# A change to a kernel

A Trainium2 kernel in raw Bass. Each change is traced through the code before it is run; then its result is given, and at the end why.

## The inputs

From the reference program:

~~~python
D_MODEL = 1024
BATCH = 1
SEQ = 512
DEPTH = 2
N_A_LAYERS = DEPTH // 2
N_B_LAYERS = DEPTH - N_A_LAYERS
LRU_WIDTH = D_MODEL * 3 // 2
LRU_BLOCKS = 16
LRU_BLOCK_W = LRU_WIDTH // LRU_BLOCKS
CONV_WIDTH = 4
LRU_C = 8.0
N_Q_HEADS = 16
N_KV_HEADS = 2
GROUP = N_Q_HEADS // N_KV_HEADS
HEAD_DIM = 64
ATT_WIDTH = N_Q_HEADS * HEAD_DIM
WINDOW = 128
BLOCK = 128
EPS = 1e-6
DEPTH_2 = 1
GRID_W = 64
A_HEADS = D_MODEL // (2 * HEAD_DIM)
A_KV_HEADS = A_HEADS // 4
A_WINDOW = 128
A_BLOCK = 128
B_HEADS = D_MODEL // (2 * HEAD_DIM)
B_KH_MAX = 8
B_KW = 16
D_FF = 4 * D_MODEL
A_WIDTH = A_HEADS * HEAD_DIM
A_KV_WIDTH = A_KV_HEADS * HEAD_DIM
B_WIDTH = B_HEADS * HEAD_DIM
IN_WIDTH = A_WIDTH + 2 * A_KV_WIDTH + 3 * B_WIDTH + 2 * D_MODEL
_drawn_inputs = setup_inputs
def setup_inputs(seed=0):
    out = dict(first_inputs(seed))
    for name, value in second_inputs(seed + 1).items():
        if name != "x":
            out[name + "_2"] = value
    return out
def setup_inputs(seed=0):
    import zlib
    import numpy as np
    out = dict(_drawn_inputs(seed))
    spreads = {}
    factors = {'a_norm_g': 5.0,
     'a_gate_r_b': 8.0,
     'a_gate_i_b': 8.0,
     'kv_norm_g': 8.0,
     'k_norm_g': 8.0,
     'b_norm_g': 8.0,
     'q_norm_g': 8.0,
     'sinks': 27.527,
     'norm_mix_2': 8.0,
     'b_gate_2': 200.0,
     'sink_2': 8.0,
     'rpb_2': 43.338,
     'norm_mlp_2': 25.368,
     'norm_final_2': 22.863}
    for name, (base, spread) in spreads.items():
        noise = np.random.default_rng([zlib.crc32(name.encode()), seed]).standard_normal(out[name].shape)
        drawn = base * np.exp(spread * noise) if base else spread * noise
        out[name] = __import__('jax').numpy.asarray(drawn.astype(out[name].dtype))
    for name, factor in factors.items():
        out[name] = (out[name] * factor).astype(out[name].dtype)
    return out
~~~

## The kernel

This version passes the check below. Parts that the changes do not touch are left out, as marked.

~~~python
import concourse.bass as bass
from concourse import mybir
from contextlib import ExitStack
import numpy as np
F = mybir.dt.float32
R = mybir.dt.float32r
ACT = mybir.ActivationFunctionType
ALU = mybir.AluOpType
S = 512
D = 1024
KD = 8
LW = 1536
NBLK = 4
UT = 8
NRAW = 3
NHL = 4
KH = 4
ROUNDS = 4
# ... lines 19 to 21 left out
BW = 96
PIECE = [slice(32 * m, 32 * m + 32) for m in range(3)]
# ... lines 24 to 47 left out
REGION = {"P1": (0, 1), "P6": (0, 1), "P7": (0, 1), "P4": (0, 1), "P5": (2, 3), "P3": (2, 3), "P2": (4, 5)}
OPENS = ("P1", "P5", "P2")
FORM = {"P1": 0, "P4": 1, "P2": 2, "P5": 3, "P7": 4, "P6": 5, "P3": 6}
ADDS_TO = {"P1": "11", "P5": "22", "P6": "12", "P3": "12", "P7": "22", "P2": "11", "P4": "21"}
# ... lines 52 to 60 left out
class Stream:
    def __init__(self, e):
        self.e, self.had = e, {}
    def wait_ge(self, sem, value):
        if self.had.get(id(sem), 0) < value:
            self.had[id(sem)] = value
            self.e.wait_ge(sem, value)
# ... lines 68 to 79 left out
class Chunks:
    def __init__(self):
        self.tiles, self.of, self.bank, self.frees, self.evicted, self.before = [], [], {}, {}, {}, {}
        self.end, self.ring, self.at, self.n_dve, self.n_act, self.user = {}, 7, 0, 0, 0, {}
        self.at_cross = {}
        self.units, self.unit_of = [], []
        self.added, self.last_add = {}, {}
    def take(self, name):
        b = self.at % self.ring
        self.at = b + 1
        self.bank[name], self.before[name], self.user[b] = b, self.user.get(b), name
    def take_in(self, name, b):
        self.bank[name], self.before[name], self.user[b] = b, self.user.get(b), name
    def octet(self, o, x, y, z):
        for part, b in (("X", x), ("Y", y), ("Z", z)):
            self.take_in(("oc", o, part), b)
        for p in OCT:
            name = ("oc", o, p)
            self.bank[name] = self.bank["oc", o, OCT_BANK[p]]
            for i in range(4):
                self.tiles.append((name, i, i == 3))
            self.end[name] = len(self.tiles) - 1
            self.unit(("ring" if p in ("P1", "P2", "P4") else "sum", o, p), 4)
    def run(self, name, k0, k1, k):
        for i in range(k0, k1):
            self.tiles.append((name, i, i == k - 1))
# ... lines 106 to 110 left out
    def unit(self, kind, size):
        for first in range(len(self.unit_of), len(self.tiles), size):
            for s in range(size):
                self.unit_of.append((len(self.units), s))
            self.units.append((kind, first, first + size - 1))
    def downs(self, r):
        for p in REGION:
            for s in range(2):
                self.bank["dn", r, p, s] = REGION[p][s]
        for n, p in enumerate(PARTS):
            kk = PARTS[:n].count(p)
            if r == ROUNDS - 1 and n >= len(PARTS) - 2:
                break
            self.down_unit(r, p, kk, [(s, k) for s in range(2) for k in (2 * kk, 2 * kk + 1)])
            self.unit(("form", r, p, kk), 4)
        if r == ROUNDS - 1:
# ... lines 127 to 134 stand in the diff
            if k == 0:
                self.take_in(name, REGION[p][s])
            self.tiles.append((name, k, k == KH - 1))
            if k == KH - 1:
                self.end[name] = len(self.tiles) - 1
                self.n_dve += 1
                self.added[name] = self.last_add.get((ADDS_TO[p], s), 0)
                self.last_add[ADDS_TO[p], s] = self.n_dve
                self.frees[name] = ("dve", self.n_dve)
    def gates(self, g):
        names = [(kind, c) for c in range(3 * g, 3 * g + 3) for kind in ("gr", "gi")]
        for name in names:
            self.take(name)
            self.tiles.append((name, 0, True))
# ... lines 149 to 168 left out
    ch = Chunks()
# ... lines 170 to 199 left out
    ch.ring, ch.at = 3, 1
# ... lines 201 to 204 left out
    ch.ring = 2
    for c in range(4, 16):
        ch.one(("bq", c), KD)
    ch.ring = 3
    ch.group([("wb", j) for j in range(3)], KD, 4)
    ch.ring = 7
    for j in range(3, KD):
        ch.one(("wb", j), KD)
    ch.ring = 3
# ... lines 214 to 224 left out
    ch.ring, ch.side_user = 2, ch.user[2]
# ... lines 226 to 262 left out
def build(nc, xT, wst, woc, wcr, par, cst, nbias, msk, wdn, fin, out):
    ctx = ExitStack()
    with ctx:
        def sem(n):
            return ctx.enter_context(nc.semaphore(n))
# ... lines 268 to 271 left out
        ch = gemm_plan()
# ... lines 273 to 279 left out
        end = ch.end
# ... lines 281 to 283 left out
        stat = sb("stat", [128, 4, 8])
# ... lines 285 to 297 left out
        wh_t = sb("wh", [128, NHL, UT * 128], R)
        wl_t = sb("wl", [128, NHL, UT * 128], R)
        rstd = sb("rstd", [128, S])[:, :]
        sq = [sb(f"sq{i}", [128, S])[:, :] for i in range(2)]
        ssq = sb("ssq", [128, S])[:, :]
        xgh = sb("xgh", [128, KD, S], R)
        xgl = sb("xgl", [128, KD, S], R)
        bank = [ctx.enter_context(nc.psum_tensor(f"ps{i}", [128, 512], F))[:, :] for i in range(8)]
# ... lines 306 to 376 left out
        fh = sb("fh", [128, KH, 7, 256], R, ph)
        fl = sb("fl", [128, KH, 7, 256], R, ph)
        xtok = sb("xtok", [128, 4, D], F, ph)
# ... lines 380 to 395 left out
        raw_first = sem("raw_first")
        raw_in = [sem(f"raw_in{i}") for i in range(NRAW)]
        x_in = [sem(f"x_in{i}") for i in range(5)]
        par_in, cst_in, cst2_in = (sem(n) for n in ("par_in", "cst_in", "cst2_in"))
        bias_in = [sem(f"bias_in{i}") for i in range(4)]
        out_done = sem("out_done")
        b_in = {q: [sem(f"b{q}_in{i}") for i in range(2)] for q in (11, 12, 21, 22)}
        fin_in, piece_done = sem("fin_in"), sem("piece_done")
        cross_in = [sem(f"cross_in{i}") for i in range(2)]
        mask_in, pack_done, mask_done = sem("mask_in"), sem("pack_done"), sem("mask_done")
        warm_done, tile_done, nb_done = (sem(n) for n in ("warm_done", "tile_done", "nb_done"))
        hsum_done, swap_in = sem("hsum_done"), sem("swap_in")
        sums_in, hq_done, hl_done, nh_done, nl_done = (sem(n) for n in ("sums_in", "hq_done", "hl_done", "nh_done", "nl_done"))
        vturn_done, score_done, turn_done, prod_done = (sem(n) for n in ("vturn_done", "score_done", "turn_done", "prod_done"))
        hi_done, xh_done, kvh_done, sq_done, ln_done, rstd_done = (
            sem(n) for n in ("hi_done", "xh_done", "kvh_done", "sq_done", "ln_done", "rstd_done"))
        exp_lam, ci_done, xsh_done, th_done, gate_read, a_done, t_done, c_done, yh_done = (
            sem(n) for n in ("exp_lam", "ci_done", "xsh_done", "th_done", "gate_read", "a_done", "t_done",
                             "c_done", "yh_done"))
        hln_done, hrq_done, v_done, exp_done, es1_done, pta_done, o_done = (
            sem(n) for n in ("hln_done", "hrq_done", "v_done", "exp_done", "es1_done", "pta_done", "o_done"))
        rstd8_done, y2h_done, gt_done, mh_done, fsq_done, fh_done = (
# ... lines 418 to 425 stand in the diff
        conv_done = [sem(f"conv_done{i}") for i in range(2)]
        xsl_done, silu_done, ix_done, c2_done, scan_done, y_done = (
            sem(n) for n in ("xsl_done", "silu_done", "ix_done", "c2_done", "scan_done", "y_done"))
        qn_done, ke_done, bias_done, es0_done, es2_done, rd_done, ptd_done = (
            sem(n) for n in ("qn_done", "ke_done", "bias_done", "es0_done", "es2_done", "rd_done", "ptd_done"))
        silu2_done, y2_done, y2l_done, ka_done, qb_done, ol_done, mb_done, ml_done, fl_done = (
            sem(n) for n in ("silu2_done", "y2_done", "y2l_done", "ka_done", "qb_done", "ol_done", "mb_done",
                             "ml_done", "fl_done"))
        wt_in, wu_in, wt_sum, wu_sum, ww_done = (sem(n) for n in ("wt_in", "wu_in", "wt_sum", "wu_sum", "ww_done"))
        hz_done, fsum_done, tfh_done, tfl_dve, tfl_late = (sem(n) for n in ("hz_done", "fsum_done", "tfh_done", "tfl_dve", "tfl_late"))
        pbc_done, vc_done, oa_done, og_done, om_done = (sem(n) for n in ("pbc_done", "vc_done", "oa_done", "og_done", "om_done"))
        zero_in, u0_done, sum_done, b_done, yl_done, nrm_done = (
            sem(n) for n in ("zero_in", "u0_done", "sum_done", "b_done", "yl_done", "nrm_done"))
# ... lines 439 to 449 left out
        lo, hi = slice(0, 64), slice(64, 128)
# ... lines 451 to 453 left out
        first_parts = [slice(0, 384), slice(384, 1024)]
        def blk(n):
            return slice(n * 128, n * 128 + 128)
# ... lines 457 to 460 left out
        C_X = end["oc", 1, "P4"] + 1
# ... lines 462 to 464 left out
        UP_AT = [ch.units[form_no[r, "P1", 0] - 2 * KH][1] for r in range(ROUNDS)]
        DN_END = [end["dn", r, "P4", 1] + 1 for r in range(ROUNDS)]
        ev_at, last = {}, 0.0
# ... lines 468 to 475 left out
        def ev_no(name):
            return ch.frees[name][1]
        V_NO = {("v1",): 1, ("va",): 2, ("vt", 0): 3, ("vt", 1): 4, ("vt", 2): 5, ("vt", 3): 6}
        def wait_bank(q, name):
# ... lines 480 to 492 left out
            else:
                q.wait_ge(ev_done, ev_no(p))
        def unit_free(q, v):
            if v >= NHL:
                q.wait_ge(tile_done, ch.units[v - NHL][2] + 1)
# ... lines 498 to 502 left out
        def form_there(q, r, p, kk):
# ... lines 504 to 507 left out
            else:
                b, done = {"P5": (t14, t1_done), "P6": (b11, t2_done), "P7": (b12, t3_done), "P4": (t14, t4_done)}[p]
                q.wait_ge(done, n)
# ... lines 511 to 520 left out
        def form_split(q, form):
            q.wait_ge(tfh_done, FORMS_HIGH.index(form) + 1)
            if form in LOW_DVE:
                q.wait_ge(tfl_dve, LOW_DVE.index(form) + 1)
            else:
                q.wait_ge(tfl_late, LOW_LATE.index(form) + 1)
# ... lines 527 to 531 left out
        def form_no_(r, k, part):
            n = (2 * KH + 1) * r + 2 * k
            return n + ({"A11": 1, "A": 2, "S": 3} if k == KH - 1 else {"A11": 1, "A": 1, "S": 2})[part]
# ... lines 535 to 579 left out
        def plan_steps(kind):
# ... lines 581 to 583 left out
            for n in range(a, z + 3):
                done = [m for m in ((n - 4, n - 3) if paired else (n - 3,)) if a <= m and not (paired and n % 2)]
# ... lines 586 to 638 left out
        LOW_AFTER.update({oct_no[1, "P1"]: 3.3, oct_no[1, "P4"] + 1: 3.3})
        for u in range(5, 32):
            UNIT_AT[u] = ch.units[u][1] - (15.0, 18.0, 17.0, 17.0, 17.0, 23.0, 18.0, 15.0, 18.0, 17.0, 15.0, 15.0, 21.0, 17.0, 13.0, 15.0, 13.0, 15.0, 13.0, 13.0, 15.0, 15.0, 17.0, 18.0, 15.0, 15.0, 15.0)[u - 5]
            LOW_AFTER[u] = 2.25
        for u in range(len(UNIT_AT) + 1, n_units):
            if oct_no[0, "P1"] <= u < oct_no[1, "P4"] + 1 + NHL:
                UNIT_AT[u] = max(ch.units[u - NHL][2] + 2.0, UNIT_AT[u - 1] + 3.6)
            elif u < form_no[0, "P1", 0]:
                UNIT_AT[u] = max(ch.units[u][1] - 20.0, UNIT_AT[u - 1] + 5.0)
            else:
                late = {("P5", 1): 3.2, ("P4", 1): -1.5}.get(ch.units[u][0][2:], 0.0)
                UNIT_AT[u] = max(ch.units[u - NHL][2] + 2.0 + late, UNIT_AT[u - 1] + 3.2)
# ... lines 651 to 664 left out
            return bank[2 if i > 4 else TB[1] if i % 2 else PV]
        SUMS = {1: "wa", 2: "wb", 3: "wc"}
        def gate_tick(c):
            return end["gi", c] + (2.2, 4.2, 7.2)[c % 3]
        def root_tick(g):
            return gate_tick(3 * g + 2) + (5.5, 5.5, 4.0, 1.5)[g]
        def scan_tick(c):
            g, m = c // 3, c % 3
            return ev_at["silu", c + 3] + (0.3, 0.3, 0.3)[m] if g < 3 else root_tick(g) + 3.5 + 3.5 * m
        def y_tick(c):
# ... lines 675 to 680 stand in the diff
                q.wait_ge(fsum_done, ("M1", "T3", "M2", "T4").index(name) + 1)
            if name in ("T3", "M2"):
                q.wait_ge(tile_done, end["pa", 7] + 1)
            elif name != "T4":
                q.wait_ge(tile_done, end["z", 25] + 1)
            else:
                q.wait_ge(ol_done, 8)
        def row_done(q, n, half):
            p = {(1, 1): "P3", (1, 0): "P2", (0, 1): "P7", (0, 0): "P4"}[n // 2, half]
            q.wait_ge(ev_done, ev_no(("dn", FINAL, p, n % 2)))
        def row_tick(n, half):
            if half:
                return ev_at["dn", FINAL, "P3" if n > 1 else "P7", 1] + 1.2
            return ev_at["dn", FINAL, "P2" if n > 1 else "P4", n % 2] + 1.0
# ... lines 695 to 701 left out
        def _(e):
            q = Stream(e)
            def weights():
                for w in range(wst.shape[0]):
                    if w == 0:
                        yield -75
                        e.dma_start(raw_t[:, 0, first_parts[0]], wst[0, :, first_parts[0]]).then_inc(raw_first, 16)
                        continue
                    v = ring[w]
                    late = oct_no[0, "P1"] <= v < oct_no[1, "P4"] + 1 + NRAW
                    yield (-64, -60)[w - 1] if w < NRAW else max(ch.units[v][1] - 40.0, UNIT_AT[ring[w - NRAW]] + 3.0 if late else 0.0)
                    if w >= NRAW:
                        unit_split(q, ring[w - NRAW])
                        old = ch.units[ring[w - NRAW]][0]
                        if len(old) == 3 and old[2] != "P4":
                            q.wait_ge(ww_done, 2 * old[1] + (1 if old[2] == "P1" else 2))
                    e.dma_start(raw_t[:, w % NRAW, :], wst[w, :, :]).then_inc(raw_in[w % NRAW], 16)
            def downs():
                for r in range(ROUNDS):
                    for n, (b, quarter, kk) in enumerate([(b11, 11, 0), (b12, 12, 0), (b11, 11, 1), (b12, 12, 1),
                                                          (b22, 22, 0), (b22, 22, 1), (b21, 21, 0), (b21, 21, 1)]):
                        yield UP_AT[r] + 6.0 + 5.0 * n
                        if r:
                            unit_split(q, form_no[r - 1, "P4", 1])
                        else:
                            q.wait_ge(tile_done, C_END)
                            if quarter == 21:
                                x_turned(q)
                        e.dma_start(b[:, kk, :], wdn[8 * r + n, :, :]).then_inc(b_in[quarter][kk], 16)
# ... lines 731 to 784 left out
            def swaps():
# ... lines 786 to 790 left out
                q.wait_ge(ev_done, ev_no(("z", 4)))
                e.dma_start(kea[lo, 1, :], gu_c[0][hi, :]).then_inc(swap_in, 16)
                e.dma_start(kea[hi, 0, :], gu_c[0][lo, :]).then_inc(swap_in, 16)
            def stores():
                yield 5000
                for i, n in enumerate((2, 3, 0)):
                    q.wait_ge(out_dve, i + 1)
                    q.wait_ge(out_pool, i + 1)
                    e.dma_start(out[:, n, :], xtok[:, n, :]).then_inc(out_done, 16)
                q.wait_ge(out_dve, 4)
                e.dma_start(out[:, 1, 0:512], xtok[:, 1, 0:512]).then_inc(out_done, 16)
# ... lines 802 to 804 left out
        def _(e):
# ... lines 806 to 814 left out
            def gates_cross(g):
                q.wait_ge(cross_in[g % 2], 16 * (g // 2 + 1))
                q.wait_ge(piece_done, 3 * g + 3)
                for n, kind in enumerate(("gr", "gi")):
                    for to in range(3):
                        done = e.matmul(bank[ch.bank[kind, 3 * g + to]][PIECE[to]], crossw[0:BW, g % 2, n, to, :], pieces[0:BW, :],
                                        start=False, stop=False, skip_group_check=True)
                done.then_inc(tile_done, 1)
# ... lines 823 to 857 left out
                return x_ready(3, k)
            def down_tile(name, k, high, low, stop):
                _, r, p, s = name
                n = form_no_(r, k, "A11" if p == "P1" else "A" if FORM[p] < 3 else "S")
                q.wait_ge(fh_done, n)
                q.wait_ge(fl_done, n)
                a, b = fh[:, k, FORM[p], blk(s)], fl[:, k, FORM[p], blk(s)]
                o = bank[ch.bank[name]]
                on = p not in OPENS
# ... lines 867 to 872 stand in the diff
                high, low = form_at[OCT_FORM[p]]
                if i == 0 and p in ("P6", "P7", "P3"):
                    q.wait_ge(vc_done, 3 * o + {"P6": 1, "P7": 3, "P3": 2}[p])
                if i == 0 and p == "P4":
                    q.wait_ge(oa_done, 3 * o + 2)
                opens = p in ("P1", "P5", "P2")
                half = i // 2
                out_ = bank[ch.bank[name]][:, 256 * half:256 * half + 256]
                for k in (2 * (i % 2), 2 * (i % 2) + 1):
                    w = slice(512 * half + 128 * k, 512 * half + 128 * k + 128)
                    x = slice(256 * k, 256 * k + 256)
                    e.matmul(out_, wh_t[:, v % NHL, w], high[:, x], start=(i == 0 and k == 0 and opens), stop=False, skip_group_check=True)
                    e.matmul(out_, wh_t[:, v % NHL, w], low[:, x], start=False, stop=False, skip_group_check=True)
                    done = e.matmul(out_, wl_t[:, v % NHL, w], high[:, x], start=False, stop=(i == 3 and k == 3), skip_group_check=True)
                done.then_inc(tile_done, 1)
            def gemm():
                for t, (name, k, stop) in enumerate(ch.tiles):
                    yield float(t)
                    u, s = ch.unit_of[t]
# ... lines 892 to 898 left out
                            q.wait_ge(rstd_done, 1)
                        if name[0] == "wb" and ch.bank[name] in SB2:
                            q.wait_ge(bias_done, 64)
                        if name[0] == "pb" and ch.bank[name] in (2, 3, 4):
                            q.wait_ge(bias_done, 128)
                        if name[0] == "pb" and ch.bank[name] > 4:
                            q.wait_ge(ol_done, 8)
                    q.wait_ge(hi_done, 1 if t < 3 else u + 2)
                    q.wait_ge(lo_done, 1 if t < 3 else u + 2)
                    if name[0] == "dn":
# ... lines 909 to 914 stand in the diff
                    if name[0] == "oc":
                        octet_tile(name, k, u)
                        continue
                    high = wh_t[:, u % NHL, blk(s)]
                    low = wl_t[:, u % NHL, blk(s)]
                    o = bank[ch.bank[name]]
                    if t == 0:
                        q.wait_ge(xh_done, 1)
                        e.matmul(o, high, xgh[:, 0, :], start=True, stop=False)
                        e.matmul(o, low, xgh[:, 0, :], start=False, stop=False)
                        q.wait_ge(xl_done, 1)
                        e.matmul(o, high, xgl[:, 0, :], start=False, stop=False).then_inc(tile_done, 1)
                        continue
# ... lines 928 to 930 left out
                    done = e.matmul(o, low, a, start=False, stop=stop)
                    if t in ch.at_cross:
                        gates_cross(ch.at_cross[t])
                    else:
                        done.then_inc(tile_done, 1)
# ... lines 936 to 954 left out
            def turn_x():
                for s in range(2):
                    yield UP_AT[0] + (16.5, 26.5)[s]
                    q.wait_ge(ev_done, ev_no(("wc", 7)))
                    q.wait_ge(xtok_done, 2 * s)
                    q.wait_ge(xd_done, 2 * s)
                    for n in (s, 2 + s):
                        for j in range(KD):
                            done = e.transpose(bank[2 * (n // 2) + j // 4][:, blk(j % 4)], xt[:, j, blk(n)], ident)
                        done.then_inc(xturn_done, 1)
            def warm_up():
                yield -60
                q.wait_ge(zero_in, 1)
                for _ in range(5):
                    done = e.matmul(bank[6][:, 0:256], ssq[:, 0:128], ssq[:, 0:256], start=True, stop=True)
                done.then_inc(warm_done, 1)
            def head_sums():
                for i in range(9):
# ... lines 973 to 976 left out
                    q.wait_ge(ev_done, ev_no(("wa", 7)))
# ... lines 978 to 983 left out
            def turn_v(name, src, tick, o):
                yield tick
                q.wait_ge(ev_done, ev_no(name))
# ... lines 987 to 990 left out
                for n in range(NBLK):
                    done = e.transpose(o[:, blk(n)], src[:, blk(n)], ident)
                done.then_inc(vturn_done, 1)
            def scores(kind):
                for m in range(*SETS[kind][:2]):
                    job = jobs[m]
                    for i in (0, 2):
# ... lines 998 to 1006 left out
                        for p, r in ((0, lo), (1, hi)):
# ... lines 1008 to 1013 left out
                            elif kind == "w":
                                q.wait_ge(ev_done, ev_no(("z", 3)))
# ... lines 1016 to 1018 left out
                            else:
                                c = job["c"]
                                q.wait_ge(ev_done, ev_no(("z", 10 + c)))
                                q.wait_ge(qb_done, c + 1)
                                q.wait_ge(ev_done, ev_no(("z", 6 + c)))
# ... lines 1024 to 1029 left out
            def side_free(m):
                if jobs[m]["kind"] == "s":
                    q.wait_ge(qn_done, 9)
                elif m == 25:
                    q.wait_ge(ev_done, ev_no(ch.side_user))
                    copy_done(q, bank_read[jobs[24]["u0"] - 1])
                    copy_done(q, bank_read[jobs[24]["u0"] - 2])
            def turns(kind):
                for m in range(*SETS[kind][:2]):
                    job = jobs[m]
                    for kb in range(job["turns"]):
# ... lines 1041 to 1052 left out
                        for i in range(4):
                            q.wait_ge(nrm_done, 4 * m + i + 1)
                            done = e.transpose(turn_bank(m, t)[:, blk(i)], p_tile(m, i)[0][:, blk(kb)], ident)
                        done.then_inc(turn_done, 1)
            def prods(kind):
                for m in range(*SETS[kind][:2]):
                    job = jobs[m]
                    half = job["half"]
                    for kb in range(job["nk"]):
# ... lines 1062 to 1075 left out
                        if kind == "n":
                            for i in range(2):
                                a = 2 * half + i
                                for p, r in ((0, lo), (1, hi)):
                                    h = 2 * job["c"] + p
                                    done = e.matmul(grid_block(bank[PV][r, :], a), Vb[:, key_block(a, kb), 64 * h:64 * h + 64],
                                                    src[:, blk(2 * i + p)], start=first and i == 0, stop=final and i == 1)
                        else:
                            v = V1 if kind == "s" else Va
                            g = job["g"]
                            for p, r in ((0, lo), (1, hi)):
                                done = e.matmul(bank[PV][r, 256 * half:256 * half + 256], v[:, job["k0"] + kb, 64 * g:64 * g + 64],
                                                src.rearrange("p (c h t) -> p c h t", c=2, h=2)[:, :, p, :], start=first, stop=final)
                        done.then_inc(prod_done, 1)
            lanes = [warm_up(), gemm(), turn_x(), head_sums(),
# ... lines 1091 to 1098 left out
        def _(e):
# ... lines 1100 to 1105 left out
            def weights_high():
# ... lines 1107 to 1109 left out
                e.activation(wh_t[:, 0, first_parts[1]], raw_t[:, 0, first_parts[1]], ACT.Copy).then_inc(hi_done, 1)
                for v, (kind, _, _) in enumerate(ch.units):
# ... lines 1112 to 1122 left out
                    e.activation(wh_t[:, v % NHL, :], src, ACT.Copy).then_inc(hi_done, 1)
            def first_high():
                for k in range(KD):
                    yield X_AT[k]
                    q.wait_ge(x_in[x_part[k]], 16)
                    e.activation(xgh[:, k, :], xt[:, k, :], ACT.Copy, scale=gx[:, 80 - KD + k:81 - KD + k]).then_inc(xh_done, 1)
            def first_squares():
                for k in range(KD):
                    yield SQ_AT[k]
                    q.wait_ge(x_in[x_part[k]], 16)
                    e.activation(sq0[k], xt[:, k, :], ACT.Square).then_inc(sq_done, 1)
# ... lines 1134 to 1138 left out
            def norm(s):
# ... lines 1140 to 1142 left out
                if s:
                    q.wait_ge(ev_done, ev_no([("silu", 11), ("bq", 15), ("z", 25)][s - 1]))
                    if s == 3:
                        q.wait_ge(hz_done, 8)
                e.activation(rstd, bank[NB], ACT.Ln, bias=C_("eps", 0)).then_inc(ln_done, 1)
                q.wait_ge(ln_done, s + 1)
                e.activation(rstd, rstd, ACT.Exp, scale=-0.5).then_inc(rstd_done, 1)
            def copy_x():
                for s in range(2):
                    for n, h in ((s, 1), (2 + s, 0)):
                        yield UP_AT[0] + (17.5, 27.5)[s] + n // 2
                        q.wait_ge(xturn_done, 2 * s + n // 2 + 1)
                        q.wait_ge(tile_done, C_END)
                        e.activation(xtok[:, n, 512 * h:512 * h + 512], bank[2 * (n // 2) + h], ACT.Copy).then_inc(xtok_done, 1)
            def row_norms():
                for i, n in enumerate((2, 3, 0, 1)):
                    yield row_tick(n, 1)
                    row_done(q, n, 1)
                    q.wait_ge(half_sum, i)
                    q.wait_ge(nb_done, 4)
                    e.activation(ssq, xtok[:, n, 512:1024], ACT.Square, accum_out=stat[:, 0, n:n + 1]).then_inc(half_sum, 1)
                    q.wait_ge(half_sum, i + 1)
# ... lines 1165 to 1177 stand in the diff
                        q.wait_ge(row_rstd, i + 1)
                        q.wait_ge(gain_done, i + 1)
                        e.activation(xtok[:, n, 512:1024], xtok[:, n, 512:1024], ACT.Copy, scale=stat[:, 3, 4 + n:5 + n]).then_inc(out_act, 1)
            def conv(c):
                yield ev_at["conv", c] + 0.8
                q.wait_ge(ev_done, ev_no(("conv", c)))
                q.wait_ge(scan_done, c - 5)
                e.activation(xs[c % 6], ub[c % 2][:, 3:3 + S], ACT.Identity, scale=P_("cw", 36 + c),
                             bias=P_("cb", c)).then_inc(ci_done, 1)
                yield ev_at["conv", c] + 7.0
# ... lines 1188 to 1191 left out
            def silu(c):
                yield ev_at["silu", c] + 0.8
                q.wait_ge(ev_done, ev_no(("silu", c)))
                q.wait_ge(silu_done, c)
                e.activation(th_a, gu_a, ACT.Tanh, scale=0.5).then_inc(th_done, 1)
            def gate(c):
# ... lines 1198 to 1202 left out
                e.activation(trr, bank[ch.bank["gr", c]], ACT.Tanh, scale=0.5, bias=drvc(HBR + c, HBR + c + 1)).then_inc(gate_read, 1)
                q.wait_ge(tile_done, end["gi", c] + 1)
                q.wait_ge(ix_done, c - 2)
                e.activation(tii[c % 3], bank[ch.bank["gi", c]], ACT.Tanh, scale=0.5,
                             bias=drvc(HBI + c, HBI + c + 1)).then_inc(gate_read, 1)
# ... lines 1208 to 1210 left out
                e.activation(aa[c % 3], trr, ACT.Exp, scale=drvc(NL4 + c, NL4 + c + 1), bias=drvc(NL4 + c, NL4 + c + 1)).then_inc(a_done, 1)
                q.wait_ge(yh_done, c - 2)
                q.wait_ge(yl_done, c - 2)
                e.activation(cc[c % 3], trr, ACT.Tanh, scale=drvc(PL2 + c, PL2 + c + 1), bias=drvc(PL2 + c, PL2 + c + 1)).then_inc(t_done, 1)
            def roots(g):
                yield root_tick(g)
                for c in range(3 * g, 3 * g + 3):
                    q.wait_ge(t_done, c + 1)
                    e.activation(cc[c % 3], cc[c % 3], ACT.Sqrt, scale=0.25).then_inc(c_done, 1)
# ... lines 1220 to 1223 left out
            def splits(s, j):
# ... lines 1225 to 1227 left out
                q.wait_ge(ev_done, ev_no(name))
                if s == 1:
                    q.wait_ge(yl_done, 12)
                    e.activation(y2h[:, j, :], xt[:, j, :], ACT.Copy, scale=P_("kv_g", j)).then_inc(kvh_done, 1)
                q.wait_ge(tile_done, (0, A_X, B_X, C_X)[s])
                e.activation(xgh[:, j, :], xt[:, j, :], ACT.Copy, scale=P_(("", "b_g", "mix_g", "mlp_g")[s], j)).then_inc(xh_done, 1)
# ... lines 1234 to 1242 left out
                e.activation(sq[n % 2], xt[:, j, :], ACT.Square).then_inc(sq_done, 1)
# ... lines 1244 to 1252 left out
            def head_squares():
                for i in range(9):
                    yield head_tick(i) + 0.8
                    q.wait_ge(ev_done, ev_no(HEAD_CHUNKS[i]))
# ... lines 1257 to 1260 left out
                    e.activation(sqh[i % 2], HEAD_U[i], ACT.Square).then_inc(sq_done, 1)
# ... lines 1262 to 1267 left out
            def norm_high(s):
# ... lines 1269 to 1275 left out
                e.activation(sqh[0], ssq, ACT.Copy).then_inc(nh_done, 1)
            def head_roots():
                for i in range(9):
                    yield sum_tick(i) + 1.2
                    q.wait_ge(hsum_done, i + 1)
                    e.activation(sq[i % 2], head_bank(i), ACT.Ln, bias=C_("eps", 0)).then_inc(hln_done, 1)
                    q.wait_ge(hln_done, i + 1)
                    e.activation(head_bank(i), sq[i % 2], ACT.Exp, scale=-0.5).then_inc(hrq_done, 1)
# ... lines 1284 to 1290 left out
            def silu_b(c):
                yield ev_at["bq", 8 + c] + 1.1
                q.wait_ge(ev_done, ev_no(("bq", 8 + c)))
                q.wait_ge(silu2_done, c - 1)
                e.activation(th_b[c % 2], gu_b[c % 2], ACT.Tanh, scale=0.5).then_inc(th_done, 1)
# ... lines 1296 to 1300 left out
            def exps(kind):
                for m in range(*SETS[kind][:2]):
                    w = 128 * jobs[m]["nk"]
                    for i in range(4):
# ... lines 1305 to 1310 left out
                        e.activation(pa, pa, ACT.Exp, scale=-1.0, bias=stat_(m, 0, i, i + 1),
                                     accum_out=stat_(m, 1, i, i + 1)).then_inc(exp_done, 1)
# ... lines 1313 to 1329 left out
            def outs():
                for m in range(1, 32, 2):
# ... lines 1332 to 1335 left out
                    if job["kind"] == "s":
                        g, n = job["g"], job["n"]
                        e.activation(q1[:, 4 * g:4 * g + 4, blk(n)], src, ACT.Copy).then_inc(o_done, 1)
                    elif job["kind"] == "w":
                        e.activation(yah[:, :, blk(job["n"])], src, ACT.Copy).then_inc(o_done, 1)
                    else:
                        e.activation(ybh[:, job["c"], :], bank[PV], ACT.Copy).then_inc(o_done, 1)
            def eighth():
# ... lines 1344 to 1346 left out
                e.activation(rstd8, rstd, ACT.Copy, scale=0.125).then_inc(rstd8_done, 1)
            def gates_c():
                for m in range(8):
                    yield ev_at["z", 18 + m] + 0.8
                    q.wait_ge(ev_done, ev_no(("z", 18 + m)))
                    if m < 2:
                        q.wait_ge(vturn_done, 5 + m)
                    else:
                        q.wait_ge(ev_done, ev_no(("pa", m - 2)))
# ... lines 1356 to 1362 left out
            def forms_high():
                for name in sorted(FORMS_HIGH, key=lambda f: FORMS_HIGH.index(f)):
                    yield FORM_AT + HIGH_AT[name]
                    form_ready(q, name)
                    e.activation(by_chunk(form_at[name][0]), form_of[name], ACT.Copy,
                                 scale=-1.0 if name == "M2" else 1.0).then_inc(tfh_done, 1)
# ... lines 1369 to 1378 left out
            def octet_gates(o):
                for n in range(4):
                    p = OCT_OUT[n][0]
                    cs, _, v = out_block(o, n)
# ... lines 1383 to 1390 left out
                    for i in range(2):
                        c = HBG + 8 + cs.start + i
                        e.activation(v[:, 256 * i:256 * i + 256], src[:, 256 * i:256 * i + 256], ACT.Tanh,
                                     scale=-0.5 if n % 2 else 0.5, bias=drvc(c, c + 1)).then_inc(og_done, 1)
            def merged_high(o):
                for n in range(4):
                    cs, half, _ = out_block(o, n)
# ... lines 1398 to 1430 left out
            lanes = [load_x0(), weights_high(), first_high(), first_squares(), exp_lambda(), head_squares(), head_roots(), outs(), eighth(), gates_c(), copy_pb(), forms_high(), copy_x(), row_norms(), stores()]
# ... lines 1432 to 1442 left out
        def _(e):
# ... lines 1444 to 1573 left out
            def conv(c):
                u, x_ = ub[c % 2], xs[c % 6]
# ... lines 1576 to 1688 left out
            def biases(kind):
                for m in range(*SETS[kind][:2]):
                    job = jobs[m]
                    w = 128 * job["nk"]
                    for i in range(4):
# ... lines 1694 to 1709 left out
                        if kind == "s":
                            h = head(job, i)
                            bias = D1 if job["n"] else D1[:, 128:256]
# ... lines 1713 to 1799 left out
            def value_b(c):
# ... lines 1801 to 1804 left out
                e.tensor_tensor(th_c[c % 2].rearrange("p (b r c) -> p b r c", b=4, r=8), grid_keys(bank[ch.bank[name]]),
                                grid_keys(rstd), ALU.mult).then_inc(ev_done, 1)
            def query_b(c):
# ... lines 1808 to 1814 left out
                e.tensor_tensor(qb[:, c, 384:512].rearrange("p (r s c) -> p r s c", r=8, s=2), grid_block(o, 3),
                                grid_block(rstd8, 3), ALU.mult).then_inc(ev_done, 1)
            def out_lows():
                for m in range(17, 32, 2):
# ... lines 1819 to 1821 left out
                    if job["kind"] == "w":
                        src = bank[PV].rearrange("p (c t) -> p c t", c=4)
                        e.tensor_tensor(yal[:, :, blk(job["n"])], src, f32(yah[:, :, blk(job["n"])]), ALU.subtract).then_inc(ol_done, 1)
# ... lines 1825 to 1837 left out
            def merge_a():
                for j in range(KD):
# ... lines 1840 to 1844 left out
                    e.scalar_tensor_tensor(mg[:, j, :], th_c[j % 2], 1.0, bank[ch.bank[name]], ALU.add, ALU.mult).then_inc(ev_done, 1)
# ... lines 1846 to 1862 left out
            def form_sums():
# ... lines 1864 to 1867 left out
                q.wait_ge(ev_done, ev_no(("pa", 7)))
# ... lines 1869 to 1902 left out
            def octet_adds(o):
                for n in range(3):
                    p = OCT_OUT[n][0]
                    _, _, v = out_block(o, n)
# ... lines 1907 to 1910 left out
            def merge_b(o):
                for n in range(4):
# ... lines 1913 to 1919 left out
                    q.wait_ge(ev_done, ev_no(("pa", 7)))
                    e.tensor_tensor(mg[:, cs, half], mg[:, cs, half], two(v), ALU.add).then_inc(mb_done, 1)
            def merged_low(o):
                for n in range(4):
                    cs, half, _ = out_block(o, n)
# ... lines 1925 to 1930 left out
            def ups(r, c):
# ... lines 1932 to 1937 left out
                e.scalar_tensor_tensor(rl[c % 2], bank[ch.bank[name]], 0.0, rstd, ALU.max, ALU.mult).then_inc(ev_done, 1)
            def pairs(r, k):
                pair = KH * r + k
                f0 = 1 if k == KH - 1 else 0
                if f0:
                    yield ev_at["up", r, 2 * k] + 3.4
                    q.wait_ge(fh_done, form_no_(r, k, "A11"))
                    e.tensor_tensor(fl[:, k, 0, :], fa[:, pair % 2, 1, :], f32(fh[:, k, 0, :]), ALU.subtract).then_inc(fl_done, 1)
                b = ev_at["up", r, 2 * k + 1]
# ... lines 1947 to 1949 left out
                if pair:
                    q.wait_ge(fh_done, form_no_((pair - 1) // KH, (pair - 1) % KH, "S"))
                    q.wait_ge(fl_done, form_no_((pair - 1) // KH, (pair - 1) % KH, "S"))
                e.tensor_tensor(fs[:, 0, :], a21, a22, ALU.add).then_inc(fs_done, 1)
                e.tensor_tensor(fs[:, 1, :], a11, a21, ALU.subtract).then_inc(fs_done, 1)
                q.wait_ge(fs_done, 4 * pair + 1)
                e.tensor_tensor(fs[:, 2, :], fs[:, 0, :], a11, ALU.subtract).then_inc(fs_done, 1)
                q.wait_ge(fs_done, 4 * pair + 3)
                e.tensor_tensor(fs[:, 3, :], a12, fs[:, 2, :], ALU.subtract).then_inc(fs_done, 1)
                yield b + 4.2
                q.wait_ge(fh_done, form_no_(r, k, "A"))
                if r:
                    q.wait_ge(tile_done, DN_END[r - 1])
                e.tensor_tensor(fl[:, k, f0:3, :], fa[:, pair % 2, 1 + f0:4, :], f32(fh[:, k, f0:3, :]), ALU.subtract).then_inc(fl_done, 1)
                yield b + 6.0
                q.wait_ge(fh_done, form_no_(r, k, "S"))
                e.tensor_tensor(fl[:, k, 3:7, :], fs[:, :, :], f32(fh[:, k, 3:7, :]), ALU.subtract).then_inc(fl_done, 1)
            def acc_(name, s):
                row, half = PLACE[name]
                return xtok[:, row + s, 512 * half:512 * half + 512]
            def copy_x():
                for s in range(2):
                    for n, name in enumerate(("21", "12")):
                        yield UP_AT[0] + (19.0, 29.0)[s] + n
                        q.wait_ge(xturn_done, 2 * s + n + 1)
                        q.wait_ge(tile_done, C_END)
                        e.tensor_copy(acc_(name, s), bank[3 * n]).then_inc(xd_done, 1)
            def downs(r, p, s):
                name = ("dn", r, p, s)
                yield ev_at[name]
                q.wait_ge(tile_done, end[name] + 1)
# ... lines 1981 to 1988 stand in the diff
                    q.wait_ge(row_rstd, i + 1)
                    q.wait_ge(fin_in, 32)
                    x_ = xtok[:, n, 0:512]
                    e.scalar_tensor_tensor(x_, x_, stat[:, 3, 4 + n:5 + n], sq[0], ALU.mult, ALU.mult).then_inc(out_dve, 1)
            lanes = [zeros(), weights_low(), weight_sums_here(), first_low(), first_sums(), derive(), heads(), head_norm(), key_copies(), value(), key_a(),
                     value_a(), query_a(), out_lows(), gates_c(), merge_a(), normal_x(), forms_low(), form_sums(), forms_low_sums(), row_outs()]
            lanes += [lane(o) for o in range(2) for lane in (gate_adds, octet_adds, merge_b, merged_low)]
            lanes += [lane(c) for c in range(12) for lane in (conv, silu, gate, scan)] + [inputs(g) for g in range(4)]
            lanes += [y_low(c) for c in range(12)]
            lanes += [norm_low(s) for s in (1, 2, 3)] + [head_low(i) for i in range(LOW_BY_VECTOR)]
            lanes += [residual(s, j) for s in (1, 2, 3) for j in range(KD)]
            lanes += [lane(c) for c in range(8) for lane in (silu_b, y_mix)]
            lanes += [lane(kind) for kind in SETS for lane in (biases, turn_copies)]
# ... lines 2002 to 2008 stand in the diff
            q = Stream(e)
            def zeros():
                yield -50
                for u in ub:
                    e.memset(u[:, 0:3], 0.0).then_inc(u0_done, 1)
            def first_sums():
                for k in range(0, KD, 2):
                    yield SQ_AT[k] + 1.3
                    q.wait_ge(sq_done, k + 1)
                    if k == 0:
                        q.wait_ge(warm_done, 1)
                        e.tensor_scalar(ssq, sq0[0], 1.0, 1.0, ALU.mult, ALU.mult).then_inc(sum_done, 1)
                    else:
                        q.wait_ge(sum_done, k // 2)
                        e.tensor_tensor(ssq, ssq, sq0[k], ALU.add).then_inc(sum_done, 1)
            def sums(s):
                n0, t0 = (0, 8, 25, 33)[s], (0, 4, 12, 20)[s]
                for j in range(KD):
                    yield ev_at[SUMS[s], j] + 1.6
                    q.wait_ge(sq_done, n0 + j + 1)
                    if j == 0:
                        q.wait_ge(nb_done, s)
                        e.tensor_scalar(ssq, sq[(n0 + j) % 2], 1.0, 1.0, ALU.mult, ALU.mult).then_inc(sum_done, 1)
                    else:
                        q.wait_ge(sum_done, t0 + j)
                        e.tensor_tensor(ssq, ssq, sq[(n0 + j) % 2], ALU.add).then_inc(sum_done, 1)
            def head_low(i):
                yield head_tick(i) + 1.2
                q.wait_ge(ev_done, ev_no(HEAD_CHUNKS[i]))
# ... lines 2038 to 2076 left out
            def row_gains():
                for i, n in enumerate((2, 3, 0, 1)):
# ... lines 2079 to 2081 left out
                    e.tensor_tensor(xtok[:, n, 512:1024], xtok[:, n, 512:1024], sq[1], ALU.mult).then_inc(gain_done, 1)
                for i, n in enumerate((2, 3, 0)):
                    yield row_tick(n, 0) + 3.0
                    q.wait_ge(row_rstd, i + 1)
                    q.wait_ge(gain_done, i + 1)
                    x_ = xtok[:, n, 512:1024]
                    e.tensor_scalar(x_, x_, stat[:, 3, 4 + n:5 + n], 1.0, ALU.mult, ALU.mult).then_inc(out_pool, 1)
# ... lines 2089 to 2095 left out
            lanes = [zeros(), first_sums(), row_gains()] + [sums(s) for s in (1, 2, 3)]
# ... lines 2097 to 2202 left out
def down_weights(w):
    w = w.reshape(ROUNDS, 2, 2, 2, 128, 2, 512)
    units = []
# ... lines 2206 to 2247 left out
    both = np.stack([first, ~first], axis=1)
# ... lines 2249 to 2277 left out
~~~

## The check

Each version is built for the chip and then run in the instruction-level simulator with its race detector on. The run must end, and the outputs must be finite and agree with the reference within bounds. A version can fail by a data race, a semaphore race, a deadlock, NaN or inf, wrong values, a read of memory that it has not written, or a refusal by the build. The simulator fills memory that was never written with NaN and refuses most reads of bytes that still belong to an earlier tile.

## Change 1, to the kernel above

~~~diff
--- before.py
+++ after.py
@@ -127,8 +127,8 @@
             t = len(self.tiles)
             self.down_unit(r, "P4", 0, [(s, k) for s in range(2) for k in range(KH)])
             for i in range(8):
-                self.unit_of.append((len(self.units) + i // 2 % 2, 2 * (i // 4) + i % 2))
-            self.units += [(("form", r, "P4", 0), t, t + 5), (("form", r, "P4", 1), t + 2, t + 7)]
+                self.unit_of.append((len(self.units) + (i // 2 if i < 4 else i) % 2, i % 4))
+            self.units += [(("form", r, "P4", 0), t, t + 6), (("form", r, "P4", 1), t + 2, t + 7)]
     def down_unit(self, r, p, kk, steps):
         for s, k in steps:
             name = ("dn", r, p, s)
@@ -418,8 +418,8 @@
             sem(n) for n in ("rstd8_done", "y2h_done", "gt_done", "mh_done", "fsq_done", "fh_done"))
         xturn_done, xtok_done, half_sum, half_var, row_sum, row_ln, row_rstd, out_act = (
             sem(n) for n in ("xturn_done", "xtok_done", "half_sum", "half_var", "row_sum", "row_ln", "row_rstd", "out_act"))
-        t1_done, t2_done, t3_done, t4_done, fs_done, gain_done, out_dve, xd_done = (
-            sem(n) for n in ("t1_done", "t2_done", "t3_done", "t4_done", "fs_done", "gain_done", "out_dve", "xd_done"))
+        t1_done, t2_done, t3_done, t4_done, fs_done, quarter_done, quarter_sum, quarter_var, gain_done, out_dve, xd_done = (
+            sem(n) for n in ("t1_done", "t2_done", "t3_done", "t4_done", "fs_done", "quarter_done", "quarter_sum", "quarter_var", "gain_done", "out_dve", "xd_done"))
         out_pool = sem("out_pool")
         lo_done, xl_done, kvl_done, odd_done, drv_done, ev_done = (
             sem(n) for n in ("lo_done", "xl_done", "kvl_done", "odd_done", "drv_done", "ev_done"))
@@ -675,6 +675,7 @@
             done = [step_at["prod", m, jobs[m]["nk"] - 1] for m in (7, 15)]
             return max(ev_at["bq", 8 + c] + 2.4, done[c // 4] + 1.4 + (1.1 if c > 3 else 6.0) * (c % 4))
         FINAL = ROUNDS - 1
+        LAST = ("dn", FINAL, "P4", 1)
         def form_ready(q, name):
             q.wait_ge(hz_done, {"B11": 4}.get(name, 8))
             if name in ("M1", "T3", "M2", "T4"):
@@ -867,6 +868,19 @@
                 e.matmul(o, a, high, start=(k == 0 and not on), stop=False, skip_group_check=on)
                 e.matmul(o, a, low, start=False, stop=False, skip_group_check=on)
                 e.matmul(o, b, high, start=False, stop=stop, skip_group_check=on).then_inc(tile_done, 1)
+            def last_down_tile(name, i, v):
+                _, r, p, s = name
+                o = bank[ch.bank[name]][:, 256 * (i // 2):256 * (i // 2) + 256]
+                for k in (2 * (i % 2), 2 * (i % 2) + 1):
+                    n = form_no_(r, k, "A" if FORM[p] < 3 else "S")
+                    q.wait_ge(fh_done, n)
+                    q.wait_ge(fl_done, n)
+                    a, b = fh[:, k, FORM[p], blk(s)], fl[:, k, FORM[p], blk(s)]
+                    w = slice(512 * (k % 2) + 256 * (i // 2), 512 * (k % 2) + 256 * (i // 2) + 256)
+                    e.matmul(o, a, wh_t[:, v % NHL, w], start=False, stop=False, skip_group_check=True)
+                    e.matmul(o, a, wl_t[:, v % NHL, w], start=False, stop=False, skip_group_check=True)
+                    done = e.matmul(o, b, wh_t[:, v % NHL, w], start=False, stop=(k == KH - 1), skip_group_check=True)
+                done.then_inc(tile_done, 1)
             def octet_tile(name, i, v):
                 _, o, p = name
                 form_split(q, OCT_FORM[p])
@@ -909,6 +923,9 @@
                         if k == 0 and name[1] == 0:
                             q.wait_ge(xtok_done, 4)
                             q.wait_ge(xd_done, 4)
+                        if name == LAST:
+                            last_down_tile(name, k, u)
+                            continue
                         half = slice(512 * (k % 2), 512 * (k % 2) + 512)
                         down_tile(name, k, wh_t[:, u % NHL, half], wl_t[:, u % NHL, half], stop)
                         continue
@@ -1165,13 +1182,21 @@
                     e.activation(stat[:, 1, n:n + 1], stat[:, 0, n:n + 1], ACT.Identity, scale=1.0 / D, bias=C_("eps", 0)).then_inc(half_var, 1)
                 for i, n in enumerate((2, 3, 0, 1)):
                     yield row_tick(n, 0)
-                    row_done(q, n, 0)
                     q.wait_ge(row_sum, i)
                     q.wait_ge(half_sum, 4)
-                    e.activation(ssq, xtok[:, n, 0:512], ACT.Square, accum_out=stat[:, 2, n:n + 1]).then_inc(row_sum, 1)
+                    q.wait_ge(half_var, i + 1)
+                    before, rest = stat[:, 1, n:n + 1], 0
+                    if n == 1:
+                        q.wait_ge(quarter_done, 1)
+                        e.activation(ssq[:, 0:256], xtok[:, n, 0:256], ACT.Square, accum_out=stat[:, 0, 5:6]).then_inc(quarter_sum, 1)
+                        q.wait_ge(quarter_sum, 1)
+                        e.activation(stat[:, 1, 5:6], stat[:, 0, 5:6], ACT.Identity, scale=1.0 / D, bias=before).then_inc(quarter_var, 1)
+                        q.wait_ge(quarter_var, 1)
+                        before, rest = stat[:, 1, 5:6], 256
+                    row_done(q, n, 0)
+                    e.activation(ssq[:, rest:512], xtok[:, n, rest:512], ACT.Square, accum_out=stat[:, 2, n:n + 1]).then_inc(row_sum, 1)
                     q.wait_ge(row_sum, i + 1)
-                    q.wait_ge(half_var, i + 1)
-                    e.activation(stat[:, 3, n:n + 1], stat[:, 2, n:n + 1], ACT.Ln, scale=1.0 / D, bias=stat[:, 1, n:n + 1]).then_inc(row_ln, 1)
+                    e.activation(stat[:, 3, n:n + 1], stat[:, 2, n:n + 1], ACT.Ln, scale=1.0 / D, bias=before).then_inc(row_ln, 1)
                     q.wait_ge(row_ln, i + 1)
                     e.activation(stat[:, 3, 4 + n:5 + n], stat[:, 3, n:n + 1], ACT.Exp, scale=-0.5).then_inc(row_rstd, 1)
                     if n == 1:
@@ -1981,8 +2006,17 @@
                 q.wait_ge(xtok_done, 4)
                 q.wait_ge(xd_done, 4)
                 q.wait_ge(ev_done, ch.added[name])
-                x_ = acc_(ADDS_TO[p], s)
-                e.tensor_tensor(x_, bank[ch.bank[name]], x_, ALU.add).then_inc(ev_done, 1)
+                x_, done_ = acc_(ADDS_TO[p], s), bank[ch.bank[name]]
+                if name == LAST:
+                    e.tensor_tensor(x_[:, 256:512], done_[:, 256:512], x_[:, 256:512], ALU.add).then_inc(ev_done, 1)
+                else:
+                    e.tensor_tensor(x_, done_, x_, ALU.add).then_inc(ev_done, 1)
+            def first_quarter():
+                yield ev_at[LAST] - 2.0
+                q.wait_ge(tile_done, end[LAST] - 1)
+                q.wait_ge(ev_done, ch.added[LAST])
+                x_ = acc_(ADDS_TO["P4"], 1)[:, 0:256]
+                e.tensor_tensor(x_, bank[ch.bank[LAST]][:, 0:256], x_, ALU.add).then_inc(quarter_done, 1)
             def row_outs():
                 for i, n in enumerate((2, 3, 0, 1)):
                     yield row_tick(n, 0) + (1.0, 3.0, 2.6, 2.6)[n]
@@ -2002,7 +2036,7 @@
             lanes += [lane(c) for c in range(4) for lane in (key_b, value_b, query_b)]
             lanes += [ups(r, c) for r in range(ROUNDS) for c in range(2 * KH)]
             lanes += [pairs(r, k) for r in range(ROUNDS) for k in range(KH)]
-            lanes += [downs(r, p, i) for r in range(ROUNDS) for p in REGION for i in range(2)] + [copy_x()]
+            lanes += [downs(r, p, i) for r in range(ROUNDS) for p in REGION for i in range(2)] + [copy_x(), first_quarter()]
             merge(lanes)
         @block.gpsimd
         def _(e):
~~~

### Trace

1. The hunks, in order.
- `downs` plan: changes `unit_of` for the eight last-round P4 tiles; the last tile of unit ("form", 3, "P4", 0) moves from t+5 to t+6.
- Three new semaphores: `quarter_done`, `quarter_sum`, `quarter_var`.
- `LAST = ("dn", 3, "P4", 1)`.
- `last_down_tile`: matmuls into 256-column halves of `bank[ch.bank[LAST]]`, reading `fh`, `fl`, `wh_t`, `wl_t`.
- `gemm`: sends the tiles of LAST to `last_down_tile(name, k, u)`.
- `row_norms` on ScalarE: row 1 is squared in two quarters; new cells `stat[:, 0, 5]`, `stat[:, 1, 5]`; `row_done` and the `half_var` wait move.
- `downs` on VectorE adds only columns 256:512 for LAST; `first_quarter` adds columns 0:256, waits on `tile_done` and `ev_done`, increments `quarter_done`.
- `first_quarter()` joins the VectorE lanes.

2. Unit mapping. The steps are `(s, k)` for s in 0..1, k in 0..3, so tiles t..t+3 are s=0 and t+4..t+7 are LAST with i = 0..3. For plan index 0..3 the unit offset is `i // 2 % 2` = 0, 0, 1, 1. For 4..7 it is `i % 2` = 0, 1, 0, 1. In `last_down_tile`, tile i uses k in `(2 * (i % 2), 2 * (i % 2) + 1)`: k = 0,1 for i = 0, 2 and k = 2,3 for i = 1, 3. Unit kk holds k = 2kk, 2kk+1 by `down_unit(r, p, kk, ... (2 * kk, 2 * kk + 1))`, so tile and unit agree. Unit 0 is last used at t+6 and unit 1 at t+7, as `self.units` now records; `unit_free` waits on `ch.units[v - NHL][2] + 1` and follows. The slot number `i % 4` feeds `blk(s)` only on the path after the "dn" `continue`; lines 892 to 898 are left out.

3. Weight slices. `w` starts at `512 * (k % 2) + 256 * (i // 2)`: for i = 0, 0:256 (k=0) and 512:768 (k=1); for i = 3, 256:512 (k=2) and 768:1024 (k=3). All lie within `UT * 128` = 1024. The old `half` was `512 * (k % 2)` wide 512, so each output half meets its own weight columns. Operands: stationary `fh[:, k, FORM[p], blk(1)]` 128×128 float32r, moving 128×256 float32r, output 256 fp32 columns inside one bank. The waits `fh_done`, `fl_done` at `form_no_(3, k, "A")` (FORM["P4"] = 1) cover both stationary reads for each k; `hi_done`, `lo_done` at `u + 2` cover the weights.

4. Accumulation. REGION["P4"] = (0, 1), so LAST is bank 1. P4 is not in OPENS, and every new matmul has `start=False`. Bank 1 was opened by P1 with `start=(k == 0 and not on)` over all 512 columns, which sets every written-bit, and no later matmul of P6, P7 or P4 clears them. Each column half receives k = 0..3, three products each, added onto the running sum. The `stop=(k == KH - 1)` now fires at i = 1 and i = 3; the Trainium skill, page "PSUM — Partial Sum Buffer", states that the last-matmul flag has no effect on the bits. The sums equal the old ones.

5. `tile_done` counts. Each tile increments once, so after tile index n the count is n+1; `downs` waits `end[name] + 1`. `end[LAST]` = t+7. The four LAST tiles bring the count to t+5, t+6, t+7, t+8, that is `end[LAST] - 2`, `- 1`, `+ 0`, `+ 1`. `first_quarter` waits `end[LAST] - 1` = t+6, met when tile i = 1 completes. The increment sits on the last matmul of the tile, and the Trainium skill, page "TensorE: Matmul & The Clock Gate", states that matmuls complete in program order. So columns 0:256 of bank 1 are final at that wait: the read-after-write on those bytes is closed.

6. Is the bank idle during that read? Tiles i = 2 and i = 3 write `bank[1][:, 256:512]` on all 128 partitions, six matmuls each. Their waits: `hi_done`/`lo_done` for units already waited on at i = 0, 1, and `fh_done`/`fl_done` values already met; `Stream.wait_ge` emits nothing for those. `wait_bank` is partly left out, and the printed lines give it no `quarter_done`; the diff adds no wait on `quarter_done` to the TensorE stream. The only waiter on `quarter_done` is ScalarE. In the other direction, `first_quarter` waits for t+6 only and for `ev_done` at `ch.added[LAST]`, the earlier add into ("21", 1), which says nothing about tiles t+6 and t+7. So `e.tensor_tensor(x_, bank[ch.bank[LAST]][:, 0:256], x_, ALU.add)` and twelve matmuls into the same bank and the same quadrants have no order either way. The PSUM page states that two engines on one bank and quadrant collide even on disjoint columns, and that the guard must be by bank and quadrant, not by address. The read is released at the moment TensorE starts tile i = 2, so the overlap is the normal schedule. This is a PSUM bank conflict on bank 1.

7. SBUF side of `first_quarter`. `x_` is `acc_("21", 1)[:, 0:256]`; PLACE is left out, but `row_done` maps (n=1, half 0) to P4, s=1, which gives `xtok[:, 1, 0:256]`. The earlier add is covered by `ch.added[LAST]`, and that add itself waited `xd_done` 4. One PSUM input, one SBUF input: legal on VectorE. The later add for LAST touches 256:512 only and still increments `ev_done` once, so `ev_no` values hold. Its tick `ev_at[LAST]` follows `ev_at[LAST] - 2.0`; the waits of `first_quarter` depend on TensorE and on an add whose order lies in the left-out `merge`.

8. ScalarE, order (2, 3, 0, 1). For i = 0..2, `before = stat[:, 1, n]`, `rest = 0`: unchanged apart from the earlier `half_var` wait. For i = 3: `row_sum` ≥ 3 orders the new `ssq[:, 0:256]` write after the previous square; `quarter_done` orders the read of `xtok[:, 1, 0:256]`; `quarter_sum` orders `stat[:, 0, 5]`; `half_var` ≥ 4 orders `before`; `quarter_var` orders `stat[:, 1, 5]`. The Ln argument is q2/D + (q1/D + (half/D + eps)), the full mean square. Column 5 lies within `[128, 4, 8]`. Other users of `stat` (`stat_`) are partly left out.

9. `row_outs` rewrites `xtok[:, 1, 0:512]` after `row_rstd` ≥ 4, which follows both squares and through them both adds. Each new semaphore has one increment and one wait for 1. TensorE waits on none of them. The semaphore total was not counted here.

10. Weighing. Indices, sums and SBUF ordering close in steps 2 to 5 and 7 to 9. Step 6 does not close: the unordered VectorE read and TensorE writes of bank 1 exist on every schedule. What remains uncertain is whether the detector tracks PSUM by bank or by bytes, as the byte ranges are disjoint; the check lists bank conflicts among data races. The forecast is a data race on bank 1 at `first_quarter`.

Verdict before the run: it fails with a data race (chance of passing: 17 in 100).

### Result

The version failed with a data race.

~~~text
PsumBankConflict: PSUM bank conflict (core 0): DVE READ(ps1) and the earlier PE WRITE(ps1) both use PSUM bank 1, partitions 0-31, and nothing orders them: the earlier instruction is PE instruction #4930 and engine DVE is only synchronized with PE instructions through #4918.
Prior Instruction I-6620 :  PE Matmult out=[dt.float32@ps1_set+256:[[512, 128], [1, 256]]] in=[dt.float32r@wh_set+768:[[4096, 128], [1, 256]], dt.float32r@fl_set+5760:[[7168, 128], [1, 128]]] start_tensor_calc=False stop_tensor_calc=True tile_size=(128, 128) tile_position=(0, 0)  update:S[tile_done]++1
Current Instruction I-11247 : DVE TensorTensor wait:S[tile_done]>=1390 out=[dt.float32@xtok_set+1024:[[4096, 128], [1, 256]]] in=[dt.float32@ps1_set:[[512, 128], [1, 256]], dt.float32@xtok_set+1024:[[4096, 128], [1, 256]]] op=AluOpType.add  update:S[quarter_done]++1
~~~

## Trying a fix

Step 6 found this fault: PE #4930 is the twelfth matmul after #4918, so tiles 2 and 3 of `LAST` are unordered with the read that waits for `tile_done` 1390. TensorE must await `quarter_done` before tile 2; delaying the read would undo the early quarter.

~~~diff
--- before.py
+++ after.py
@@ -872,4 +872,6 @@
                 _, r, p, s = name
                 o = bank[ch.bank[name]][:, 256 * (i // 2):256 * (i // 2) + 256]
+                if i == 2:
+                    q.wait_ge(quarter_done, 1)
                 for k in (2 * (i % 2), 2 * (i % 2) + 1):
                     n = form_no_(r, k, "A" if FORM[p] < 3 else "S")
~~~

The read precedes its `quarter_done` increment, and tiles 2 and 3 now follow that increment, so bank 1 is handed over in both directions. The new risk is a cycle: an earlier VectorE wait might need tile 2. The message had VectorE synchronized only through #4918, the end of tile 1, and the previous add to ("21", 1) is in round 2, so a cycle is unlikely. A hidden fault in the `stat` columns or left-out lines remains possible. Chance of passing: 88 in 100.

The patched version passed the check.

The pass confirms that the wait before tile 2 orders the pair and brings no deadlock; the patched version was not run on a chip. The patch cures the fault and gives up the overlap of VectorE's quarter add with tiles 2 and 3; ScalarE's early square may still overlap them. "TensorE must await" is too strong: keeping one column half in another bank, from the opening by P1 on, would also part the two, but no printed line shows a free bank.

## Why change 1 failed

The rule that decides the case comes from the Trainium skill, page "PSUM — Partial Sum Buffer": two engines may not use one bank and quadrant unordered, even on disjoint columns. Before the change, the add waited `end[name] + 1`, after the whole bank was written.

A run on a chip would go wrong where the accesses overlap (not run): that page reports status 1004 and mostly wrong data for colliding readers.

The trace in hindsight. One clause is false: step 10 says that the check lists bank conflicts among data races, but the check as printed does not name bank conflicts; only the result classes this one as a data race. Step 6 decided it, on the count of step 5. The message settles the doubt of step 10: between two engines, as here VectorE and TensorE, the detector judges PSUM by bank and partitions, not bytes. Step 7 inferred `xtok[:, 1, 0:256]` without `PLACE`; `xtok_set+1024` with 256 columns confirms it. Steps 2, 6, 7 and 8 rested in part on left-out lines (`gemm`, `wait_bank`, `merge`, `stat_`); the message shows that none of them orders the pair. The remark in step 6 that overlap is "the normal schedule" is a timing claim that no run shows. The trace named no second fault, and the patched version showed none in the check.

To carry over. When a change reads finished columns of a PSUM bank early, count the matmuls still to be issued into the same bank and quadrants after the awaited semaphore value. Any that remain unordered with the read can collide with it, whatever their columns, and so can an unordered read or write there by ScalarE.
